# A change to a kernel

A Trainium2 kernel in raw Bass. Each change is traced through the code before it is run; then its result is given, and at the end why.

## The inputs

From the reference program:

~~~python
D_MODEL = 2048
BATCH = 1
SEQ = 512
DEPTH = 1
DEC_BATCH = 8
DEC_SEQ = 4
PAST_LEN = 4096
PAGE_SIZE = 128
S5_WIDTH = D_MODEL // 2
S5_GROUP = 16
S5_GROUPS = S5_WIDTH // S5_GROUP
S5_STATE = 64
DT_MIN = 1e-3
DT_MAX = 1e-1
POOL_WIDTH = D_MODEL // 2
POOL_WINDOWS = (2, 4, 8, 16)
POOL_GROUPS = len(POOL_WINDOWS)
POOL_GROUP_WIDTH = POOL_WIDTH // POOL_GROUPS
POOL_BUF = max(POOL_WINDOWS) - 1
IN_WIDTH = S5_WIDTH + POOL_WIDTH + 2 * D_MODEL
PEER_KEYS = 128
PEER_EXPERTS = PEER_KEYS * PEER_KEYS
PEER_HEADS = 8
PEER_QDIM = 256
PEER_HALF = PEER_QDIM // 2
PEER_TOPK = 16
PEER_BLOCK = 128
N_MOD = 6
EPS = 1e-6
kernel_name = "hybrid_s5_pool_peer_adaln_step"
~~~

The reference program's inputs, by name, type and shape:

~~~text
x_prompt: float32 [1, 512, 2048]
x_sample: float32 [8, 4, 2048]
state_s5_re: float32 [1, 8, 64, 64]
state_s5_im: float32 [1, 8, 64, 64]
state_pool: float32 [1, 8, 15, 1024]
c_prompt: float32 [1, 2048]
c_sample: float32 [8, 2048]
w_ada: float32 [1, 2048, 12288]
b_ada: float32 [1, 12288]
g_norm1: float32 [1, 2048]
g_norm2: float32 [1, 2048]
w_in: float32 [1, 2048, 6144]
s5_a_re: float32 [1, 64, 64]
s5_a_im: float32 [1, 64, 64]
s5_log_dt: float32 [1, 64]
s5_b_re: float32 [1, 64, 64, 16]
s5_b_im: float32 [1, 64, 64, 16]
s5_c_re: float32 [1, 64, 16, 64]
s5_c_im: float32 [1, 64, 16, 64]
s5_d: float32 [1, 1024]
w_glu: float32 [1, 1024, 1024]
b_glu: float32 [1, 1024]
w_pool: float32 [1, 4, 256, 256]
pool_scale: float32 [1, 1024]
w_proj_a: float32 [1, 1024, 2048]
w_proj_b: float32 [1, 1024, 2048]
w_out: float32 [1, 2048, 2048]
peer_wq: float32 [1, 2048, 2048]
peer_keys: float32 [1, 8, 2, 128, 128]
peer_u: float32 [1, 16384, 2048]
peer_v: float32 [1, 16384, 2048]
g_final: float32 [2048]
~~~

## The kernel

This version passes the check below. Parts that the changes do not touch are left out, as marked.

~~~python
import math
from contextlib import ExitStack, contextmanager
import numpy as np
import concourse.bass as bass
from concourse import mybir
F32 = mybir.dt.float32
U32 = mybir.dt.uint32
ALU = mybir.AluOpType
ACT = mybir.ActivationFunctionType
AX = mybir.AxisListType
P = 128
D = 2048
KD = D // P
T = 512
SEQS, STEPS = 8, 4
NS = SEQS * STEPS
N = T + NS
HALF = N // 2
ROWT = T // P + 1
W = D // 2
KW = W // P
G, GC, ST = 64, 16, 64
L = 64
CHUNKS = T // L
NB, NA = 4, 8
BUF = 15
WINDOWS = (2, 4, 8, 16)
MODS = 6 * KD
SH1, SC1, GT1, SH2, SC2, GT2 = (KD * i for i in range(6))
C9 = 1 + SEQS
HEADS, TOPK = 8, 16
SLOTS = HEADS * TOPK
EPS = 1e-6
LOW = -3.0e38
TWO_PI = (6.28125, 1.9350051879882812e-3, 3.019916e-7)
ROUND = 12582912.0
SLAB = 2048
RING = 0
HT = RING + 4 * SLAB
MG = HT + KD * N
UA = MG + KD * N
UB = UA + KW * N
E = UB + KW * N
BB = E + 7168
CT = BB + 2048
US = CT + 2048
PH = US + 512
MOD = PH + 4096
CON = MOD + MODS * C9
NCON = 128 + 16 + 64 + 32 + 1
BT = CON + NCON
VT = BT + MODS
CS = VT + 56
AB = CS + KD * C9
CR = AB + 64
HL = CR + 64
H0 = HL + 64
SS = H0 + 512
ARENA = SS + 64
X1 = UA
XN = X1 + ROWT * D
KT = PH
IX = PH + 2048
GT = IX + ROWT * SLOTS
TS = GT + ROWT * SLOTS
TI = TS + ROWT * 32
BJ = TI + ROWT * 32
S5_PAIR = 4 + 4 + KD
WQ_PAIR = S5_PAIR + 4 * (CHUNKS + 1) + 1 + 2 + 1 + 3 * KD + 2
SEMS = """consts_in c_in vec_in s5par_in h0_in c_zeroed c_weights_in b_weights_in x_in wpool_in pool_in keys_in
gfinal_in silu_done pair_full pair_free product_done acc_free ada_free staged h_ready y_done y_free act_step
dve_step dve_to_act act_to_dve mods_ready col_ready ua_ready ub_ready bb_ready s5_done y_ready z_ready
glu_ready pooled yb_ready ya_ready piece_done merged_ready out_ready rows_laid state_rows state_out x1_ready
idx_ready idx_staged u_used v_used act_ready gelu_ready w_ready diag_ready peer_free fin_in fin_sum fin_row
fin_out keys_laid expand_ready xn_ready dve_stood pool_stood""".split()
class Count:
    def __init__(self, start=0):
        self.n, self.i, self.per = start, None, 0
    def step(self, k=1):
        self.n += k
        return self.value()
    def value(self):
        return self.n if self.i is None else self.n + self.i * self.per
class Own:
    def __init__(self, eng, sem, start=0):
        self.eng, self.sem, self.count = eng, sem, Count(start)
    def did(self, instruction):
        instruction.then_inc(self.sem, 1)
        self.count.step()
    def settle(self):
        self.eng.wait_ge(self.sem, self.count.value())
    def then(self, instruction):
        self.did(instruction)
        self.settle()
@contextmanager
def loop(eng, times, *counts):
    starts = [c.n for c, _ in counts]
    with eng.Fori(0, times) as i:
        for c, per in counts:
            c.i, c.per = i, per
        yield i
    for k, ((c, per), n) in enumerate(zip(counts, starts)):
        assert c.n - n == per, (k, c.n - n, per)
        c.n, c.i = n + per * times, None
def bc(ap, axis, count):
    ap = ap.unsqueeze(axis)
    shape = list(ap.shape)
    shape[axis] = count
    return ap.to_broadcast(shape)
def at(start, n):
    return bass.ds(start, n)
def layer(nc, i_, o_):
    with ExitStack() as ctx:
        A = ctx.enter_context(nc.sbuf_tensor("arena", [P, ARENA], F32))
        ps = ctx.enter_context(nc.psum_tensor("banks", [P, 4096], F32))
        s = {n: ctx.enter_context(nc.semaphore(n)) for n in SEMS}
        ring_full = [ctx.enter_context(nc.semaphore(f"ring_full{j}")) for j in range(4)]
        u_full = [ctx.enter_context(nc.semaphore(f"u_full{j}")) for j in range(4)]
        v_full = [ctx.enter_context(nc.semaphore(f"v_full{j}")) for j in range(4)]
        def V(off, n):
            return A[:, off:off + n]
        def V3(off, a, b):
            return V(off, a * b).rearrange("p (a b) -> p a b", a=a)
        def V4(off, a, b, c):
            return V(off, a * b * c).rearrange("p (a b c) -> p a b c", a=a, b=b)
# ... lines 126 to 134 left out
        ACC, ADA, YB = (bank[0], bank[1]), bank[2], bank[7]
        PAIR = ((bank[3], bank[4]), (bank[5], bank[6]))
# ... lines 137 to 142 left out
        BBT = (V3(BB, NA, 128), V3(BB + 1024, NA, 128))
        CTT = (V3(CT, NA, 128), V3(CT + 1024, NA, 128))
        ustage = V3(US, NA, L)
        W1, W2, W3, W4 = (V(PH + 512 * j, 512) for j in range(4))
        HB = [(V(PH + 2048 + 1024 * j, 512), V(PH + 2560 + 1024 * j, 512)) for j in range(2)]
# ... lines 148 to 154 left out
        x1, xn = V3(X1, ROWT, D), V3(XN, ROWT, D)
        out_prompt_rows, out_sample_rows = V(PH + 1024, 1024), V(PH + 2048, 1024)
        piece = (V(PH, HALF), V(PH + HALF, HALF))
        sig = [V(PH + (2 + j) * HALF, HALF) for j in range(4)]
        keysT, keys_nat = V3(KT, 16, 128), V3(HT + 3648, 16, 128)
        ix, gates = V(IX, ROWT * SLOTS).bitcast(U32), V(GT, ROWT * SLOTS)
        qT = (V(HT, 544 + 96), V(HT + 640, 640))
        ubuf = [V(RING + D * j, D) for j in range(4)]
        vbuf = [V(HT + D * j, D) for j in range(4)]
        gfin, gt2P, gt2S, fin = (V(MG + D * j, D) for j in range(4))
        acts, wts = ([V(KT + 256 * q + 128 * j, 128) for j in range(2)] for q in range(2))
        diag = [V(KT + 512 + 128 * j, 128) for j in range(4)]
        ixS, gS = V(KT + 1024, 32).bitcast(U32), V(KT + 1056, 32)
        uix, vix = V(KT + 1088, 4).bitcast(U32), V(KT + 1092, 4).bitcast(U32)
        psum4 = [ps[:, 0:2048], ps[:, 2048:4096]]
        block = ctx.enter_context(nc.Block())
        @block.sync
        def _(sp):
            def blocks(name):
                return i_[name].rearrange("(k p) n -> p k n", p=P)
            w_in, w_ada, w_out, w_q = (blocks(n) for n in ("w_in", "w_ada", "w_out", "peer_wq"))
            w_glu, w_pa, w_pb = (blocks(n) for n in ("w_glu", "w_proj_a", "w_proj_b"))
            history = [None] * 4
            def load_rows():
                sp.dma_start(x1[:, 0:4, :], i_["x_prompt"].rearrange("b (t p) d -> (b p) t d", p=P)
                             ).then_inc(s["x_in"], 16)
                for r in range(4):
                    sp.dma_start(A[32 * r:32 * r + 32, X1 + 4 * D:X1 + 5 * D],
                                 i_["x_sample"].rearrange("s t d -> (s t) d")).then_inc(s["x_in"], 16)
            def laps(times, slots, base):
                total = sum(x[4] for x in slots)
                read = [sum(x[4] for x in slots[:j + 1]) for j in range(4)]
                def one(i, finished):
                    for j, (w, cols, m0, step, _) in enumerate(slots):
                        if finished[j] is not None:
                            sp.wait_ge(s["product_done"], finished[j])
                        sp.dma_start((slab16 if cols == 128 else slab8)[j],
                                     w[:, :, at((i * step + m0) * cols, cols)]).then_inc(ring_full[j], 16)
                one(0, history)
                if times > 1:
                    with sp.Fori(1, times) as i:
                        one(i, [i * total + (base - total + read[j]) for j in range(4)])
                for j in range(4):
                    history[j] = base + (times - 1) * total + read[j]
                return base + times * total
            def pairs(w, m0, mods, cols=128, products=2):
                return [(w, cols, m0, 2, products), (w_ada, 128, mods, 2, 1),
                        (w, cols, m0 + 1, 2, products), (w_ada, 128, mods + 1, 2, 1)]
            load_rows()
            b = laps(8, [(w_ada, 128, j, 4, 1) for j in range(4)], 0)
            b = laps(4, pairs(w_in, 0, GT1), b)
            b = laps(4, pairs(w_in, 8, GT1 + 8), b)
# ... lines 207 to 213 left out
            b = laps(4, pairs(w_pb, 0, SC2, 256, 4), b)
            b = laps(8, [(w_in, 128, 16, 2, 2), (w_ada, 128, SC2 + 8, 1, 1),
                         (w_in, 128, 17, 2, 2), (w_pa, 256, 0, 1, 4)], b)
            b = laps(1, pairs(w_out, 0, GT2), b)
            sp.wait_ge(s["merged_ready"], 1)
            load_rows()
            b = laps(7, pairs(w_out, 2, GT2 + 2), b)
            b = laps(4, [(w_q, 128, j, 4, 2) for j in range(4)], b)
            for t in range(ROWT):
                sp.wait_ge(s["fin_row"], t + 1)
                if t < 4:
                    sp.dma_start(o_["y_prompt"].rearrange("b (t p) d -> (b p) t d", p=P)[:, t, :], x1[:, t, :]
                                 ).then_inc(s["fin_out"], 16)
                else:
                    sp.dma_start(o_["y_sample"].rearrange("s t d -> (s t) d"), A[0:NS, X1 + 4 * D:X1 + 5 * D]
                                 ).then_inc(s["fin_out"], 16)
            sp.wait_ge(s["fin_out"], 16 * ROWT)
        @block.gpsimd
        def _(pool):
# ... lines 233 to 252 left out
            for k, name in enumerate(("s5_b_re", "s5_b_im")):
                dma(b_nat[k], i_[name].rearrange("(i g) q c -> (g q) i c", g=2)).then_inc(s["b_weights_in"], 16)
            pool.wait_ge(s["c_zeroed"], 1)
            for k, name in enumerate(("s5_c_re", "s5_c_im")):
                src = i_[name].rearrange("(a b g) c q -> b g c a q", b=NB, g=2)
# ... lines 258 to 261 left out
            dma(o_["new_pool_sample"][:, 0:BUF - STEPS, :], i_["state_pool"][:, STEPS:BUF, :]
                ).then_inc(s["state_out"], 16)
            pool.wait_ge(s["state_rows"], 1)
            for k, name in enumerate(("new_s5_re_prompt", "new_s5_im_prompt")):
                dma(o_[name].rearrange("(i g) q -> i (g q)", g=2), A[0:32, PH + 128 * k:PH + 128 * k + 128]
# ... lines 267 to 272 left out
            for q in range(SEQS):
                dma(o_["new_pool_sample"][q, BUF - STEPS:BUF, :],
                    out_sample_rows[STEPS * q:STEPS * q + STEPS, :]).then_inc(s["state_out"], 16)
            pool.wait_ge(s["state_out"], 16 * 16)
            pool.wait_ge(s["x1_ready"], 1)
            dma(keys_nat, i_["peer_keys"].rearrange("h k m d -> m (h k) d")).then_inc(s["keys_in"], 16)
            staged, used = Count(), {"u": Count(), "v": Count()}
            side = {"u": (i_["peer_u"], ubuf, uix, u_full, s["u_used"]),
                    "v": (i_["peer_v"], vbuf, vix, v_full, s["v_used"])}
            def gather(kind, r, column):
                table, buf, stage, full, freed = side[kind]
                pool.wait_ge(freed, used[kind].step())
                nc.gpsimd.tensor_copy(stage[:, r:r + 1], column).then_inc(s["idx_staged"], 1)
                pool.wait_ge(s["idx_staged"], staged.step())
                pool.sem_inc(s["pool_stood"], 1)
                nc.gpsimd.indirect_dma_start(
                    buf[r], None, table, bass.IndirectOffsetOnAxis(ap=stage[:, r:r + 1], axis=0),
                ).then_inc(full[r], 16)
            pool.wait_ge(s["idx_ready"], 1)
            dma(gfin, i_["g_final"].partition_broadcast(P)).then_inc(s["gfinal_in"], 16)
            with loop(pool, 32, (staged, 4), (used["u"], 4)) as i:
                for r in range(4):
                    gather("u", r, ix[:, at(i * 4 + r, 1)])
            with loop(pool, 96, (staged, 8), (used["u"], 4), (used["v"], 4)) as i:
                for r in range(4):
                    gather("u", r, ix[:, at(i * 4 + (128 + r), 1)])
                    gather("v", r, ix[:, at(i * 4 + r, 1)])
            with loop(pool, 8, (staged, 20), (used["u"], 4), (used["v"], 16)) as i:
                for r in range(4):
                    gather("u", r, ixS[:, at(i * 4 + r, 1)])
# ... lines 303 to 307 left out
        @block.tensor
        def _(pe):
            mm = nc.tensor.matmul
            pairs, lap = Count(), Count()
            acc, ada_, h_in, yfree = Count(), Count(), Count(), Count()
            pe.sem_inc(s["y_done"], 2)
            pe.sem_inc(s["v_used"], 4)
            def turn(items):
                pe.wait_ge(s["pair_free"], pairs.step())
                for out, in_ in items:
                    last = nc.tensor.transpose(out, in_, ident[0:in_.shape[0], 0:in_.shape[0]])
                last.then_inc(s["pair_full"], 1)
            def pair():
                return PAIR[pairs.n % 2]
            def arrived(j):
                pe.wait_ge(ring_full[j], lap.value() * 16 + 16)
            def product(weights, src, blocks, halves=(0, 1)):
                for h in halves:
                    pe.wait_ge(s["acc_free"], acc.step())
                    for n, (w, k) in enumerate(zip(weights, blocks)):
                        last = mm(ACC[h][:, 0:HALF], w, src[:, k, HALF * h:HALF * h + HALF],
                                  start=n == 0, stop=n == len(blocks) - 1)
                    last.then_inc(s["product_done"], 1)
            def main16(j, src, halves=(0, 1)):
                if 0 in halves:
                    arrived(j)
                product([slab16[j][:, k, :] for k in range(16)], src, range(16), halves)
            def main8(j, src):
                arrived(j)
                for m in range(2):
                    product([slab8[j][:, k, 128 * m:128 * m + 128] for k in range(8)], src, range(8))
            def ada(j):
                arrived(j)
                pe.wait_ge(s["ada_free"], ada_.step())
                for k in range(KD):
                    last = mm(ADA[:, 0:C9], slab16[j][:, k, :], cT[:, k, :], start=k == 0, stop=k == KD - 1)
                last.then_inc(s["product_done"], 1)
            pe.wait_ge(s["consts_in"], 16)
            pe.wait_ge(s["silu_done"], 1)
            X, Z = pair()
            turn([(X[:, C9 * k:C9 * k + C9], A[0:C9, c_rows + 128 * k:c_rows + 128 * k + 128]) for k in range(KD)])
            pe.wait_ge(s["vec_in"], 96)
            X, Z = pair()
# ... lines 351 to 353 left out
            X, Z = pair()
# ... lines 355 to 357 left out
            X, Z = pair()
# ... lines 359 to 365 left out
            for k in range(2):
                X, Z = pair()
                turn([((X, Z)[a // 4][:, 128 * (a % 4):128 * (a % 4) + 128], c_wide[k][:, a, :]) for a in range(NA)])
            pe.wait_ge(s["bb_ready"], 1)
            for k in range(2):
                X, Z = pair()
                turn([((X, Z)[a // 4][:, 128 * (a % 4):128 * (a % 4) + 128],
                       b_wide[k][:, 4 * a:4 * a + 4, :].rearrange("p a b -> p (a b)")) for a in range(NA)])
            def rows_to_columns(src):
                for k in range(KD):
                    X, Z = pair()
                    turn([(X[:, 128 * t:128 * t + 128] if t < 4 else Z[:, 0:128],
                           src[:, t, 128 * k:128 * k + 128]) for t in range(ROWT)])
            def columns_to_rows(src, wide):
                for k in range(KD):
                    X, Z = pair()
                    turn([(X[:, 128 * t:128 * t + 128], src[:, k, 128 * t:128 * t + 128]) for t in range(4)]
                         + [(Z[:, 0:128], wide[:, k, :])])
# ... lines 384 to 392 left out
            def s5_in(b, n):
                X, Z = pair()
                pe.wait_ge(s["pair_free"], pairs.step())
                for k, out in enumerate((X, Z)):
                    for a in range(NA):
                        last = mm(out[:, n * a:n * a + n], BBT[k][32 * b:32 * b + 32, a, :],
                                  ustage[32 * b:32 * b + 32, a, 0:n], start=True, stop=True)
                last.then_inc(s["pair_full"], 1)
            def s5_out(b, n):
                pe.wait_ge(s["h_ready"], h_in.step())
                if b == 0:
                    pe.wait_ge(s["y_free"], yfree.step())
                hr, hi = HB[b % 2]
                for a in range(NA):
                    out = YB[32 * b:32 * b + 32, n * a:n * a + n]
                    mm(out, CTT[0][:, a, 32 * b:32 * b + 32], hr[:, n * a:n * a + n], start=True, stop=False)
                    last = mm(out, CTT[1][:, a, 32 * b:32 * b + 32], hi[:, n * a:n * a + n], start=False, stop=True)
                last.then_inc(s["y_done"], 1)
            stages = Count()
            def chunk(after):
                for b in range(NB):
                    if b < NB - 1:
                        s5_in(b + 1, L)
                    else:
                        pe.wait_ge(s["staged"], stages.step())
                        s5_in(0, after)
                    main16(2 * (b // 2), hT, (b % 2,))
                    if b % 2:
                        ada(2 * (b // 2) + 1)
                    s5_out(b, L)
                lap.step()
            pe.wait_ge(s["staged"], stages.step())
            s5_in(0, L)
            with loop(pe, CHUNKS - 1, (lap, 1), (acc, 4), (ada_, 2), (pairs, 4), (h_in, 4), (yfree, 1), (stages, 1)):
# ... lines 427 to 433 left out
            X, Z = pair()
# ... lines 435 to 437 left out
            for c0, n in ((T - BUF, BUF), (T, NS)):
                X, Z = pair()
# ... lines 440 to 446 left out
            X, Z = pair()
# ... lines 448 to 480 left out
            pe.wait_ge(s["keys_in"], 16)
            for half in range(2):
                X, Z = pair()
                turn([((X, Z)[k // 4][:, 128 * (k % 4):128 * (k % 4) + 128], keys_nat[:, 8 * half + k, :])
                      for k in range(8)])
            pe.wait_ge(s["keys_laid"], 1)
            with loop(pe, 4, (lap, 1), (acc, 8), (pairs, 4)) as i:
                for j in range(4):
                    main16(j, mT)
                    X, Z = pair()
                    pe.wait_ge(s["pair_free"], pairs.step())
                    pe.wait_ge(s["acc_free"], acc.value() + 2)
                    for t in range(ROWT):
                        last = mm(X[:, 128 * t:128 * t + 128] if t < 4 else Z[:, 0:128],
                                  qT[j % 2][:, 128 * t:128 * t + 128],
                                  V(KT, 2048)[:, at((i * 4 + j) * 128, 128)], start=True, stop=True)
                    last.then_inc(s["pair_full"], 1)
                lap.step()
            pe.wait_ge(s["expand_ready"], 3)
            for q, rows in ((0, 128), (1, 128), (0, NS), (1, NS)):
                X, Z = pair()
                off = HT + (0 if rows == 128 else 2048)
                turn([((X, Z)[k // 4][0:rows, 128 * (k % 4):128 * (k % 4) + 128],
                       V(off + rows * (8 * q + k), rows)) for k in range(8)])
            vlap, dg = Count(), Count()
            for t in range(ROWT):
                rows = 128 if t < 4 else NS
                acc4 = psum4[t % 2]
                pe.wait_ge(s["peer_free"], t + 1)
                def slots(first, last_):
                    for r in range(4):
                        pe.wait_ge(s["diag_ready"], dg.step())
                        pe.wait_ge(v_full[r], vlap.value() * 16 + 16)
                        for n in range(4):
                            last = mm(acc4[0:rows, 512 * n:512 * n + 512], diag[r][:, 0:rows],
                                      vbuf[r][:, 512 * n:512 * n + 512],
                                      start=first and r == 0, stop=last_ and r == 3)
                        last.then_inc(s["v_used"], 1)
                    vlap.step()
                slots(True, False)
# ... lines 521 to 524 left out
        def _(act):
# ... lines 526 to 530 left out
            act.sem_inc(s["ada_free"], 1)
            def read(h, out, func, free=True, **kw):
                act.wait_ge(s["product_done"], product.step())
                fn(out, ACC[h][:, 0:HALF], func, **kw).then_inc(s["acc_free"], 1)
                acc.step()
            def ada(m):
                act.wait_ge(s["product_done"], product.step())
                fn(A[:, at(MOD + m * C9, C9)], ADA[:, 0:C9], ACT.Identity, bias=A[:, at(BT + m, 1)]
                   ).then_inc(s["ada_free"], 1)
                adas.step()
            def block_of(base, m):
                return [A[:, at(base + m * N + HALF * h, HALF)] for h in range(2)]
            def done(name, k=1):
                act.wait_ge(s["acc_free"], acc.value())
                act.sem_inc(s[name], k)
            def row_norms(src, junk):
                for t in range(ROWT):
                    own.then(fn(junk, src[:, t, :], ACT.Square, accum_out=ss[:, t:t + 1]))
                act.sem_inc(s["act_to_dve"], 1)
                act.wait_ge(s["dve_to_act"], from_dve.step())
                fn(rstd, rstd, ACT.Sqrt).then_inc(s["act_to_dve"], 1)
# ... lines 552 to 565 left out
            with loop(act, 8, (product, 4), (adas, 4)) as i:
                for j in range(4):
                    ada(i * 4 + j)
            act.wait_ge(s["ada_free"], adas.value())
            act.sem_inc(s["mods_ready"], 1)
            for base, m0, name in ((UA, 0, "ua_ready"), (UB, 8, "ub_ready")):
# ... lines 572 to 577 left out
                if name == "ua_ready":
                    fn(ustage, uaT[:, :, 0:L], ACT.Copy).then_inc(s["staged"], 1)
            pairs.n = S5_PAIR
            def chunk(c, last):
                for b in range(NB):
                    read(b % 2, block_of(MG, c * 2 + b // 2)[b % 2], ACT.Sigmoid)
                    if b % 2:
                        ada(c * 2 + (SH2 + b // 2))
                    if b == 2:
                        act.wait_ge(s["pair_full"], pairs.step(4))
                        if last:
                            fn(ustage[:, :, 0:NS], uaT[:, :, T:N], ACT.Copy).then_inc(s["staged"], 1)
                        else:
                            src = V(UA, KW * N).rearrange("p (a n) -> p a n", a=KW)
                            fn(ustage, src[:, :, at(c * L + L, L)], ACT.Copy).then_inc(s["staged"], 1)
            with loop(act, CHUNKS - 1, (product, 6), (acc, 4), (adas, 2), (pairs, 4)) as c:
                chunk(c, False)
# ... lines 595 to 605 left out
            def piece_out(h):
                act.wait_ge(s["piece_done"], pieces.step())
                read(h, piece[h], ACT.Copy)
# ... lines 609 to 614 left out
            with loop(act, 8, (product, 9), (acc, 8), (adas, 1), (pieces, 4)) as i:
                act.wait_ge(s["piece_done"], pieces.value() + 2)
                for j in range(2):
                    for h in range(2):
# ... lines 619 to 621 left out
                for _ in range(2):
                    for h in range(2):
                        piece_out(h)
            act.wait_ge(s["ada_free"], adas.value())
            with loop(act, 8, (product, 6), (acc, 4), (adas, 2)) as i:
                for j in range(2):
# ... lines 628 to 635 left out
                    ada(m + GT2)
            act.wait_ge(s["ada_free"], adas.value())
            done("out_ready")
            act.wait_ge(s["x1_ready"], 1)
            row_norms(x1, V(MG + D, D))
            pairs.n = WQ_PAIR - 1
            with loop(act, 4, (product, 8), (acc, 8), (pairs, 4)):
                for j in range(4):
                    act.wait_ge(s["pair_full"], pairs.value())
                    pairs.step()
                    read(0, qT[j % 2][:, 0:HALF], ACT.Copy)
# ... lines 647 to 651 left out
            act.wait_ge(s["dve_to_act"], from_dve.step())
            fn(V(HT + 4928, ROWT * SLOTS), V(HT + 4928, ROWT * SLOTS), ACT.Exp).then_inc(s["act_to_dve"], 1)
            vused = Count()
            for st in range(ROWT + 1):
                if st:
                    t, n = st - 1, (32 if st - 1 < 4 else 8)
                    w, rows, base = wts[t % 2], (128 if t < 4 else NS), (ident if t < 4 else fold)
                    act.wait_ge(s["w_ready"], t + 1)
                    with loop(act, n, (vused, 4)) as i:
                        for r in range(4):
                            act.wait_ge(s["v_used"], vused.step())
                            fn(diag[r][:, 0:rows], base, ACT.Copy, scale=w[:, at(i * 4 + r, 1)]
                               ).then_inc(s["diag_ready"], 1)
                if st < ROWT:
                    cols = 128 if st < 4 else 32
                    act.wait_ge(s["act_ready"], st + 1)
                    fn(wts[st % 2][:, 0:cols], acts[st % 2][:, 0:cols], ACT.Gelu).then_inc(s["gelu_ready"], 1)
                if st:
                    act.wait_ge(s["fin_in"], st)
                    fn(V(KT + 1153, 1), V(KT + 1152, 1), ACT.Sqrt).then_inc(s["fin_sum"], 1)
        @block.vector
        def _(dve):
            v = nc.vector
            tt, ts, cp = v.tensor_tensor, v.tensor_scalar, v.tensor_copy
            me = Own(dve, s["dve_step"])
            did, settle, then = me.did, me.settle, me.then
            pf = Own(dve, s["pair_free"], 2)
            full, acc = Count(), Count(2)
            dve.sem_inc(s["pair_free"], 2)
            dve.sem_inc(s["y_free"], 1)
            dve.sem_inc(s["piece_done"], 2)
            dve.sem_inc(s["u_used"], 4)
            from_act = Count()
            def take():
                X, Z = PAIR[full.n % 2]
                dve.wait_ge(s["pair_full"], full.step())
                return X, Z
            def signal(name):
                settle()
                pf.settle()
                dve.sem_inc(s[name], 1)
            def to_act():
                signal("dve_to_act")
            def act_back():
                dve.wait_ge(s["act_to_dve"], from_act.step())
# ... lines 697 to 704 left out
            X, _ = take()
            pf.did(cp(V(CS, KD * C9), X[:, 0:KD * C9]))
            signal("col_ready")
            X, Z = take()
# ... lines 709 to 711 left out
            X, _ = take()
# ... lines 713 to 717 left out
            X, Z = take()
# ... lines 719 to 777 left out
            def row_norms(src, dst):
                act_back()
                then(ts(ss, ss, 1.0 / D, EPS, ALU.mult, ALU.add))
                did(v.reciprocal(rstd, ss))
                to_act()
                act_back()
                for t in range(ROWT):
                    did(ts(dst[:, t, :], src[:, t, :], rstd[:, t:t + 1], None, ALU.mult))
                signal("xn_ready")
            row_norms(x1, x1)
            for k in range(2):
                X, Z = take()
                did(ts(V(CT + 1024 * k, 512), X, (1.0, -1.0)[k], None, ALU.mult))
                pf.did(ts(V(CT + 1024 * k + 512, 512), Z, (1.0, -1.0)[k], None, ALU.mult))
            for k in range(2):
                X, Z = take()
                did(cp(V(BB + 1024 * k, 512), X))
                pf.did(cp(V(BB + 1024 * k + 512, 512), Z))
            def modulate(base, dst, gain, sc, sh):
# ... lines 797 to 799 left out
                with loop(dve, 8, (full, 2), (pf.count, 2), (me.count, 2)) as i:
                    for j in range(2):
                        k = i * 2 + j
                        X, Z = take()
# ... lines 804 to 851 left out
            def carry(hr, hi, cr, ci, w, br, bi):
                did(tt(w[0], br, hr, ALU.mult))
                did(tt(w[1], bi, hi, ALU.mult))
                did(tt(w[2], br, hi, ALU.mult))
                did(tt(w[3], bi, hr, ALU.mult))
                settle()
                did(tt(cr, w[0], w[1], ALU.subtract))
                did(tt(ci, w[2], w[3], ALU.add))
                settle()
            def unit(b, sz, view, cos, sin, cf, cr, ci, first, save):
                X, Z = take()
# ... lines 863 to 894 left out
            def outputs(chunk_columns, n):
                did(tt(W1[:, 0:NA * n].rearrange("p (a n) -> p a n", a=NA), chunk_columns, bc(dT, 2, n), ALU.mult))
                settle()
                dve.wait_ge(s["y_done"], ylast.step(4))
                tt(chunk_columns, W1[:, 0:NA * n].rearrange("p (a n) -> p a n", a=NA),
                   YB[:, 0:NA * n].rearrange("p (a n) -> p a n", a=NA), ALU.add).then_inc(s["y_free"], 1)
                dve.wait_ge(s["y_free"], yout.step())
            ylast, yout = Count(2), Count(1)
            def chunk(before):
                carry(hlr, hli, crr, cri, [V(PH + 32 * j, 32) for j in range(4)], abr, abi)
                for b in range(NB):
                    col = slice(8 * b, 8 * b + 8)
                    unit(b, 512, lambda w: w, tabc[:, b].rearrange("p a t -> p (a t)"),
                         tabs[:, b].rearrange("p a t -> p (a t)"), coef[:, b].rearrange("p a t -> p (a t)"),
                         crr[:, col], cri[:, col],
                         lambda w: w.rearrange("p (a t) -> p a t", a=NA)[:, :, 0],
                         (hlr[:, col], hli[:, col],
                          lambda w: w.rearrange("p (a t) -> p a t", a=NA)[:, :, L - 1]))
                    if b == 0 and before is not None:
                        outputs(before, L)
# ... lines 915 to 920 left out
            def by_state(w):
                return w.rearrange("p (i q) -> p i q", q=SEQS)
# ... lines 923 to 935 left out
            outputs(uaT[:, :, T:N], NS)
            dve.wait_ge(s["y_free"], yout.value())
            dve.sem_inc(s["y_ready"], 1)
            signal("s5_done")
# ... lines 940 to 947 left out
            X, Z = take()
            did(cp(A[0:32, PH:PH + 256], X[0:32, 0:256]))
            pf.did(cp(V(PH + 256, 512), Z))
            for rows, dst in ((BUF, out_prompt_rows), (NS, out_sample_rows)):
                X, Z = take()
# ... lines 953 to 956 left out
            PA, PB = V3(PH, 2, T + BUF), V3(PH + 1054, 2, T + BUF)
# ... lines 958 to 973 left out
            EX = V(PH + 2108, 1216).rearrange("p (a q e) -> p a q e", a=KW, q=SEQS)
            EB = [V(PH + 3324 + 304 * j, 304).rearrange("p (a q e) -> p a q e", a=2, q=SEQS) for j in range(2)]
            X, Z = take()
# ... lines 977 to 996 left out
            acc.n = 2 + 2 * (8 + 8 + 16 + 8 + 8)
            def gated(m, h, gate=None):
                dst = A[:, at(m * N + (MG + HALF * h), HALF)]
                if gate is None:
                    dve.wait_ge(s["acc_free"], acc.step())
                    tt(dst, dst, piece[h], ALU.mult).then_inc(s["piece_done"], 1)
                else:
                    then(tt(piece[h], piece[h], gate, ALU.mult))
                    tt(dst, dst, piece[h], ALU.add).then_inc(s["piece_done"], 1)
# ... lines 1006 to 1009 left out
            with loop(dve, 8, (acc, 8), (me.count, 4)) as i:
                acc.step(4)
                for m in range(2):
                    for h in range(2):
                        dve.wait_ge(s["acc_free"], acc.step())
                        gated(i * 2 + m, h, sig[2 * m + h])
            dve.wait_ge(s["piece_done"], 2 + 64)
# ... lines 1017 to 1023 left out
            def rows_from_pairs(dst, op):
                with loop(dve, 8, (full, 2), (pf.count, 2), (me.count, 2)) as i:
                    for j in range(2):
                        X, Z = take()
# ... lines 1028 to 1043 left out
            for half in range(2):
                X, Z = take()
# ... lines 1046 to 1057 left out
            place = [V(HT + 3760 + 80 * j, 80) for j in range(2)]
            rest = V3(HT + 5280, ROWT, 256)
            hot = V(HT + 3920, 1280).rearrange("p (n a) -> p n a", a=16)
            ids = ix.rearrange("p (t n) -> p t n", t=ROWT)
            best = gates.rearrange("p (t n) -> p t n", t=ROWT)
            assert full.n == WQ_PAIR
            def top16(src, spare, score, index):
                def stand():
                    settle()
                    dve.sem_inc(s["dve_stood"], 1)
                stand()
                for t in range(ROWT):
                    did(v.max(score[t][:, 0:8], src[t]))
                stand()
                for t in range(ROWT):
                    did(v.max_index(index[t][:, 0:8], score[t][:, 0:8], src[t]))
                    did(v.match_replace(spare[t], score[t][:, 0:8], src[t], LOW))
                stand()
                for t in range(ROWT):
                    did(v.max(score[t][:, 8:16], spare[t]))
                stand()
                for t in range(ROWT):
                    did(v.max_index(index[t][:, 8:16], score[t][:, 8:16], spare[t]))
                stand()
            with loop(dve, 8, (full, 2), (pf.count, 2), (me.count, 93)) as hd:
                for half in range(2):
                    X, Z = take()
                    src = [X[:, 128 * t:128 * t + 128] for t in range(4)] + [Z[:, 0:128]]
                    top16(src, [S2[:, t, :] for t in range(ROWT)], [tsc[:, t, half, :] for t in range(ROWT)],
                          [tix[:, t, half, :] for t in range(ROWT)])
                    dve.sem_inc(s["pair_free"], 1)
                    pf.count.step()
                for t in range(ROWT):
                    did(tt(comb[:, t], bc(tsc[:, t, 0, :], 2, 16), bc(tsc[:, t, 1, :], 1, 16), ALU.add))
                did(cp(tif, tix))
                settle()
                sc = V(HT + 5200, 80).rearrange("p (t k) -> p t k", t=ROWT)
                flat = [comb[:, t].rearrange("p a b -> p (a b)") for t in range(ROWT)]
                top16(flat, [rest[:, t, :] for t in range(ROWT)], [sc[:, t, :] for t in range(ROWT)],
                      [bj3[:, t, :] for t in range(ROWT)])
                did(cp(best[:, :, at(hd * 16, 16)], sc))
                did(ts(half_i[0], bj, 4, None, ALU.logical_shift_right))
                did(ts(half_i[1], bj, 15, None, ALU.bitwise_and))
                settle()
                for k in range(2):
                    did(cp(half_f[k], half_i[k]))
                settle()
                for k in range(2):
                    then(tt(hot, bc(half_f[k], 2, 16), bc(iota16, 1, 80), ALU.is_equal))
                    then(tt(hot.rearrange("p (t k) a -> p t k a", t=ROWT),
                            hot.rearrange("p (t k) a -> p t k a", t=ROWT), bc(tif[:, :, k, :], 2, 16), ALU.mult))
                    then(v.tensor_reduce(place[k], hot, AX.X, ALU.add))
                did(v.scalar_tensor_tensor(out=ids[:, :, at(hd * 16, 16)],
                                           in0=place[0].rearrange("p (t k) -> p t k", t=ROWT), scalar=128.0,
                                           in1=place[1].rearrange("p (t k) -> p t k", t=ROWT),
                                           op0=ALU.mult, op1=ALU.add))
                settle()
            ex = V3(HT + 4928, ROWT * HEADS, 16)
            b3 = gates.rearrange("p (n k) -> p n k", k=16)
            did(tt(ex, b3, bc(b3[:, :, 0], 2, 16), ALU.subtract))
            to_act()
            did(cp(V(HT, D).rearrange("p (k n) -> p k n", k=KD), bc(mod[:, GT2:GT2 + KD, 0], 2, 128)))
            for q in range(SEQS):
                did(cp(V3(HT + D, KD, NS)[:, :, STEPS * q:STEPS * q + STEPS],
                       bc(mod[:, GT2:GT2 + KD, 1 + q], 2, STEPS)))
            signal("expand_ready")
            act_back()
            sums = V(HT + 5760, 40)
            then(v.tensor_reduce(sums, ex, AX.X, ALU.add))
            then(v.reciprocal(sums, sums))
            did(tt(b3, ex, bc(sums, 2, 16), ALU.mult))
            settle()
            for r in range(4):
# ... lines 1131 to 1134 left out
            for dst, rows in ((gt2P, 128), (gt2S, NS)):
                for q in range(2):
                    X, Z = take()
                    did(cp(dst[0:rows, 1024 * q:1024 * q + 512], X[0:rows, :]))
                    pf.did(cp(dst[0:rows, 1024 * q + 512:1024 * q + 1024], Z[0:rows, :]))
            pf.settle()
            dve.sem_inc(s["peer_free"], 2)
            ulap = Count()
            ms, root = V(KT + 1152, 1), V(KT + 1153, 1)
            done_v = 4
            for st in range(ROWT + 1):
                if st < ROWT:
                    a_, n = acts[st % 2], (32 if st < 4 else 8)
                    with loop(dve, n, (ulap, 1)) as i:
                        for r in range(4):
                            dve.wait_ge(u_full[r], ulap.value() * 16 + 16)
                            v.scalar_tensor_tensor(out=ubuf[r], in0=ubuf[r], scalar=1.0, in1=xn[:, st, :],
                                                   op0=ALU.mult, op1=ALU.mult, accum_out=a_[:, at(i * 4 + r, 1)]
                                                   ).then_inc(s["u_used"], 1)
                        ulap.step()
                    dve.wait_ge(s["u_used"], 4 + (128 * (st + 1) if st < 4 else 512 + 32))
                    dve.sem_inc(s["act_ready"], 1)
                    dve.wait_ge(s["gelu_ready"], st + 1)
                    w = wts[st % 2][:, 0:4 * n]
                    did(tt(w, w, gates[:, SLOTS * st:SLOTS * st + SLOTS] if st < 4 else gS, ALU.mult))
                    signal("w_ready")
                if st:
                    t = st - 1
                    rows, gt2 = (128, gt2P) if t < 4 else (NS, gt2S)
                    done_v += 128 if t < 4 else 32
                    dve.wait_ge(s["v_used"], done_v)
                    if t == 0:
                        dve.wait_ge(s["gfinal_in"], 16)
                    f, x = fin[0:rows], x1[0:rows, t, :]
                    then(tt(f, psum4[t % 2][0:rows, :], gt2[0:rows], ALU.mult))
                    dve.sem_inc(s["peer_free"], 1)
# ... lines 1171 to 1175 left out
                    dve.sem_inc(s["fin_in"], 1)
                    dve.wait_ge(s["fin_sum"], t + 1)
                    then(v.scalar_tensor_tensor(out=x, in0=x, scalar=root[0:rows], in1=gfin[0:rows],
                                                op0=ALU.mult, op1=ALU.mult))
                    dve.sem_inc(s["fin_row"], 1)
INPUTS = {
# ... lines 1182 to 1189 left out
OUTPUTS = {
# ... lines 1191 to 1194 left out
RETURNED = [(1, T, D), (SEQS, STEPS, D), (1, 1, G, ST), (1, 1, G, ST), (1, 1, BUF, W), (1, SEQS, G, ST),
            (1, SEQS, G, ST), (1, SEQS, BUF, W)]
def constants():
    c = np.zeros((P, NCON), np.float32)
    c[:, 0:128] = np.eye(P)
    c[:, 128:144] = np.arange(16)
    for g, w in enumerate(WINDOWS):
        c[:, 144 + 16 * g:160 + 16 * g] = w / np.minimum(np.arange(16) + 1, w)
    c[:, 208:240] = np.tile(np.eye(NS), (4, 1))
    c[:, 240] = math.pi / 2
    return c
def kernel(**inputs):
# ... lines 1207 to 1214 left out
    for name, a in arrays.items():
        ins[name] = nc.dram_tensor(name, a.shape, F32, kind="ExternalInput").ap()
    for name, shape in OUTPUTS.items():
        outs[name] = nc.dram_tensor(name, shape, F32, kind="ExternalOutput").ap()
# ... lines 1219 to 1222 left out
~~~

## The check

Each version is built for the chip and then run in the instruction-level simulator with its race detector on. The run must end, and the outputs must be finite and agree with the reference within bounds. A version can fail by a data race, a semaphore race, a deadlock, NaN or inf, wrong values, a read of memory that it has not written, or a refusal by the build. The simulator fills memory that was never written with NaN and refuses most reads of bytes that still belong to an earlier tile.

## Change 1, to the kernel above

~~~diff
--- before.py
+++ after.py
@@ -56,7 +56,9 @@
 HL = CR + 64
 H0 = HL + 64
 SS = H0 + 512
-ARENA = SS + 64
+AT = SS + 64
+UX = AT + 256
+ARENA = UX + 8
 X1 = UA
 XN = X1 + ROWT * D
 KT = PH
@@ -71,7 +73,7 @@
 gfinal_in silu_done pair_full pair_free product_done acc_free ada_free staged h_ready y_done y_free act_step
 dve_step dve_to_act act_to_dve mods_ready col_ready ua_ready ub_ready bb_ready s5_done y_ready z_ready
 glu_ready pooled yb_ready ya_ready piece_done merged_ready out_ready rows_laid state_rows state_out x1_ready
-idx_ready idx_staged u_used v_used act_ready gelu_ready w_ready diag_ready peer_free fin_in fin_sum fin_row
+head_ready idx_ready idx_staged u_used v_used act_ready gelu_ready w_ready diag_ready peer_free fin_in fin_sum fin_row
 fin_out keys_laid expand_ready xn_ready dve_stood pool_stood""".split()
 class Count:
     def __init__(self, start=0):
@@ -162,10 +164,11 @@
         ubuf = [V(RING + D * j, D) for j in range(4)]
         vbuf = [V(HT + D * j, D) for j in range(4)]
         gfin, gt2P, gt2S, fin = (V(MG + D * j, D) for j in range(4))
-        acts, wts = ([V(KT + 256 * q + 128 * j, 128) for j in range(2)] for q in range(2))
+        acts = [V(AT + 128 * j, 128) for j in range(2)]
+        wts = [V(KT + 256 + 128 * j, 128) for j in range(2)]
         diag = [V(KT + 512 + 128 * j, 128) for j in range(4)]
         ixS, gS = V(KT + 1024, 32).bitcast(U32), V(KT + 1056, 32)
-        uix, vix = V(KT + 1088, 4).bitcast(U32), V(KT + 1092, 4).bitcast(U32)
+        uix, vix = V(UX, 4).bitcast(U32), V(UX + 4, 4).bitcast(U32)
         psum4 = [ps[:, 0:2048], ps[:, 2048:4096]]
         block = ctx.enter_context(nc.Block())
         @block.sync
@@ -183,7 +186,7 @@
                                  i_["x_sample"].rearrange("s t d -> (s t) d")).then_inc(s["x_in"], 16)
             def laps(times, slots, base):
                 total = sum(x[4] for x in slots)
-                read = [sum(x[4] for x in slots[:j + 1]) for j in range(4)]
+                read = [sum(x[4] for x in slots[:j + 1]) for j in range(len(slots))]
                 def one(i, finished):
                     for j, (w, cols, m0, step, _) in enumerate(slots):
                         if finished[j] is not None:
@@ -193,9 +196,9 @@
                 one(0, history)
                 if times > 1:
                     with sp.Fori(1, times) as i:
-                        one(i, [i * total + (base - total + read[j]) for j in range(4)])
-                for j in range(4):
-                    history[j] = base + (times - 1) * total + read[j]
+                        one(i, [i * total + (base - total + r) for r in read])
+                for j, r in enumerate(read):
+                    history[j] = base + (times - 1) * total + r
                 return base + times * total
             def pairs(w, m0, mods, cols=128, products=2):
                 return [(w, cols, m0, 2, products), (w_ada, 128, mods, 2, 1),
@@ -218,7 +221,7 @@
             sp.wait_ge(s["merged_ready"], 1)
             load_rows()
             b = laps(7, pairs(w_out, 2, GT2 + 2), b)
-            b = laps(4, [(w_q, 128, j, 4, 2) for j in range(4)], b)
+            b = laps(8, [(w_q, 128, j, 2, 2) for j in range(2)], b)
             for t in range(ROWT):
                 sp.wait_ge(s["fin_row"], t + 1)
                 if t < 4:
@@ -288,11 +291,16 @@
                 nc.gpsimd.indirect_dma_start(
                     buf[r], None, table, bass.IndirectOffsetOnAxis(ap=stage[:, r:r + 1], axis=0),
                 ).then_inc(full[r], 16)
+            heads = Count()
+            with loop(pool, HEADS - 1, (staged, TOPK), (used["u"], TOPK), (heads, 1)) as hd:
+                pool.wait_ge(s["head_ready"], heads.step())
+                for k in range(TOPK):
+                    gather("u", 2 + k % 2, ix[:, at(hd * TOPK + k, 1)])
+            pool.wait_ge(s["head_ready"], heads.step())
+            for k in range(TOPK):
+                gather("u", k % 4, ix[:, SLOTS - TOPK + k:SLOTS - TOPK + k + 1])
             pool.wait_ge(s["idx_ready"], 1)
             dma(gfin, i_["g_final"].partition_broadcast(P)).then_inc(s["gfinal_in"], 16)
-            with loop(pool, 32, (staged, 4), (used["u"], 4)) as i:
-                for r in range(4):
-                    gather("u", r, ix[:, at(i * 4 + r, 1)])
             with loop(pool, 96, (staged, 8), (used["u"], 4), (used["v"], 4)) as i:
                 for r in range(4):
                     gather("u", r, ix[:, at(i * 4 + (128 + r), 1)])
@@ -311,7 +319,6 @@
             pairs, lap = Count(), Count()
             acc, ada_, h_in, yfree = Count(), Count(), Count(), Count()
             pe.sem_inc(s["y_done"], 2)
-            pe.sem_inc(s["v_used"], 4)
             def turn(items):
                 pe.wait_ge(s["pair_free"], pairs.step())
                 for out, in_ in items:
@@ -484,16 +491,16 @@
                 turn([((X, Z)[k // 4][:, 128 * (k % 4):128 * (k % 4) + 128], keys_nat[:, 8 * half + k, :])
                       for k in range(8)])
             pe.wait_ge(s["keys_laid"], 1)
-            with loop(pe, 4, (lap, 1), (acc, 8), (pairs, 4)) as i:
-                for j in range(4):
+            with loop(pe, 8, (lap, 1), (acc, 4), (pairs, 2)) as i:
+                for j in range(2):
                     main16(j, mT)
                     X, Z = pair()
                     pe.wait_ge(s["pair_free"], pairs.step())
                     pe.wait_ge(s["acc_free"], acc.value() + 2)
                     for t in range(ROWT):
                         last = mm(X[:, 128 * t:128 * t + 128] if t < 4 else Z[:, 0:128],
-                                  qT[j % 2][:, 128 * t:128 * t + 128],
-                                  V(KT, 2048)[:, at((i * 4 + j) * 128, 128)], start=True, stop=True)
+                                  qT[j][:, 128 * t:128 * t + 128],
+                                  V(KT, 2048)[:, at((i * 2 + j) * 128, 128)], start=True, stop=True)
                     last.then_inc(s["pair_full"], 1)
                 lap.step()
             pe.wait_ge(s["expand_ready"], 3)
@@ -502,6 +509,8 @@
                 off = HT + (0 if rows == 128 else 2048)
                 turn([((X, Z)[k // 4][0:rows, 128 * (k % 4):128 * (k % 4) + 128],
                        V(off + rows * (8 * q + k), rows)) for k in range(8)])
+            pe.wait_ge(s["pair_full"], pairs.value())
+            pe.sem_inc(s["v_used"], 4)
             vlap, dg = Count(), Count()
             for t in range(ROWT):
                 rows = 128 if t < 4 else NS
@@ -680,7 +689,7 @@
             dve.sem_inc(s["pair_free"], 2)
             dve.sem_inc(s["y_free"], 1)
             dve.sem_inc(s["piece_done"], 2)
-            dve.sem_inc(s["u_used"], 4)
+            dve.sem_inc(s["u_used"], 2)
             from_act = Count()
             def take():
                 X, Z = PAIR[full.n % 2]
@@ -1061,7 +1070,13 @@
             ids = ix.rearrange("p (t n) -> p t n", t=ROWT)
             best = gates.rearrange("p (t n) -> p t n", t=ROWT)
             assert full.n == WQ_PAIR
-            def top16(src, spare, score, index):
+            filled = [Count() for _ in range(4)]
+            def dot(r, t, column):
+                dve.wait_ge(u_full[r], filled[r].step(16))
+                v.scalar_tensor_tensor(out=ubuf[r], in0=ubuf[r], scalar=1.0, in1=xn[:, t, :],
+                                       op0=ALU.mult, op1=ALU.mult, accum_out=acts[t % 2][:, column]
+                                       ).then_inc(s["u_used"], 1)
+            def top16(src, spare, score, index, dots):
                 def stand():
                     settle()
                     dve.sem_inc(s["dve_stood"], 1)
@@ -1072,19 +1087,27 @@
                 for t in range(ROWT):
                     did(v.max_index(index[t][:, 0:8], score[t][:, 0:8], src[t]))
                     did(v.match_replace(spare[t], score[t][:, 0:8], src[t], LOW))
+                dots()
                 stand()
                 for t in range(ROWT):
                     did(v.max(score[t][:, 8:16], spare[t]))
                 stand()
                 for t in range(ROWT):
                     did(v.max_index(index[t][:, 8:16], score[t][:, 8:16], spare[t]))
+                dots()
                 stand()
-            with loop(dve, 8, (full, 2), (pf.count, 2), (me.count, 93)) as hd:
+            def head(hd, before):
+                turns = [0]
+                def dots():
+                    if before is not None:
+                        for r in range(2):
+                            dot(2 + r, 0, at(before * TOPK + (2 * turns[0] + r), 1))
+                        turns[0] += 1
                 for half in range(2):
                     X, Z = take()
                     src = [X[:, 128 * t:128 * t + 128] for t in range(4)] + [Z[:, 0:128]]
                     top16(src, [S2[:, t, :] for t in range(ROWT)], [tsc[:, t, half, :] for t in range(ROWT)],
-                          [tix[:, t, half, :] for t in range(ROWT)])
+                          [tix[:, t, half, :] for t in range(ROWT)], dots)
                     dve.sem_inc(s["pair_free"], 1)
                     pf.count.step()
                 for t in range(ROWT):
@@ -1094,7 +1117,7 @@
                 sc = V(HT + 5200, 80).rearrange("p (t k) -> p t k", t=ROWT)
                 flat = [comb[:, t].rearrange("p a b -> p (a b)") for t in range(ROWT)]
                 top16(flat, [rest[:, t, :] for t in range(ROWT)], [sc[:, t, :] for t in range(ROWT)],
-                      [bj3[:, t, :] for t in range(ROWT)])
+                      [bj3[:, t, :] for t in range(ROWT)], dots)
                 did(cp(best[:, :, at(hd * 16, 16)], sc))
                 did(ts(half_i[0], bj, 4, None, ALU.logical_shift_right))
                 did(ts(half_i[1], bj, 15, None, ALU.bitwise_and))
@@ -1103,6 +1126,7 @@
                     did(cp(half_f[k], half_i[k]))
                 settle()
                 for k in range(2):
+                    dots()
                     then(tt(hot, bc(half_f[k], 2, 16), bc(iota16, 1, 80), ALU.is_equal))
                     then(tt(hot.rearrange("p (t k) a -> p t k a", t=ROWT),
                             hot.rearrange("p (t k) a -> p t k a", t=ROWT), bc(tif[:, :, k, :], 2, 16), ALU.mult))
@@ -1112,6 +1136,12 @@
                                            in1=place[1].rearrange("p (t k) -> p t k", t=ROWT),
                                            op0=ALU.mult, op1=ALU.add))
                 settle()
+                dve.sem_inc(s["head_ready"], 1)
+            head(0, None)
+            with loop(dve, HEADS - 1, (full, 2), (pf.count, 2), (me.count, 93), (filled[2], 128), (filled[3], 128)
+                      ) as hd:
+                head(hd + 1, hd)
+            dve.sem_inc(s["u_used"], 2)
             ex = V3(HT + 4928, ROWT * HEADS, 16)
             b3 = gates.rearrange("p (n k) -> p n k", k=16)
             did(tt(ex, b3, bc(b3[:, :, 0], 2, 16), ALU.subtract))
@@ -1121,6 +1151,8 @@
                 did(cp(V3(HT + D, KD, NS)[:, :, STEPS * q:STEPS * q + STEPS],
                        bc(mod[:, GT2:GT2 + KD, 1 + q], 2, STEPS)))
             signal("expand_ready")
+            for k in range(TOPK):
+                dot(k % 4, 0, slice(SLOTS - TOPK + k, SLOTS - TOPK + k + 1))
             act_back()
             sums = V(HT + 5760, 40)
             then(v.tensor_reduce(sums, ex, AX.X, ALU.add))
@@ -1139,19 +1171,15 @@
                     pf.did(cp(dst[0:rows, 1024 * q + 512:1024 * q + 1024], Z[0:rows, :]))
             pf.settle()
             dve.sem_inc(s["peer_free"], 2)
-            ulap = Count()
             ms, root = V(KT + 1152, 1), V(KT + 1153, 1)
             done_v = 4
             for st in range(ROWT + 1):
                 if st < ROWT:
-                    a_, n = acts[st % 2], (32 if st < 4 else 8)
-                    with loop(dve, n, (ulap, 1)) as i:
-                        for r in range(4):
-                            dve.wait_ge(u_full[r], ulap.value() * 16 + 16)
-                            v.scalar_tensor_tensor(out=ubuf[r], in0=ubuf[r], scalar=1.0, in1=xn[:, st, :],
-                                                   op0=ALU.mult, op1=ALU.mult, accum_out=a_[:, at(i * 4 + r, 1)]
-                                                   ).then_inc(s["u_used"], 1)
-                        ulap.step()
+                    n = 32 if st < 4 else 8
+                    if st:
+                        with loop(dve, n, *((c, 16) for c in filled)) as i:
+                            for r in range(4):
+                                dot(r, st, at(i * 4 + r, 1))
                     dve.wait_ge(s["u_used"], 4 + (128 * (st + 1) if st < 4 else 512 + 32))
                     dve.sem_inc(s["act_ready"], 1)
                     dve.wait_ge(s["gelu_ready"], st + 1)
~~~

### Trace

1. The diff, in order.
 - Layout: `AT` (256 words) and `UX` (8 words) extend the arena past `SS`.
 - `SEMS`: adds `head_ready`.
 - `acts` moves from `KT` to `AT`, and `uix`/`vix` move to `UX`.
 - `laps` sizes `read` by `len(slots)`. The w_q laps become 8 laps over slabs 0 and 1.
 - Pool: the 32-trip u loop becomes 7 heads × 16 gathers on buffers 2, 3, then 16 gathers on buffers 0..3.
 - PE: the w_q loop is 8 × 2. The `v_used` credit of 4 moves behind a `pair_full` wait.
 - DVE: the `u_used` credit is 2 at the start and 2 after the heads. `dot`, `dots` and `head` are added, head 0 is peeled, 16 dots follow `expand_ready`, and stage 0 loses its dot loop.

2. Space. HT=8192, MG=16896, UA=25600, UB=29952, E=34304, BB=41472, CT=43520, US=45568, PH=46080, MOD=50176. CON=51040, BT=51281, VT=51377, CS=51433, AB=51577, CR=51641, HL=51705, H0=51769, SS=52281. AT=52345, UX=52601, ARENA=52609 words = 210436 bytes. The Trainium skill's SBUF page gives 224 KiB minus 16 KiB of DMA scratch, which is about 208 KiB. That leaves about 2,400 bytes.

3. Do the moved buffers collide with live data? `keysT` is KT..KT+2048 and PE reads it through every head. The old `acts` (KT+0) and `uix` (KT+1088) would have overlapped it. The new ones lie beyond SS+64. `wts` and `diag` stay in KT, but ACT writes them only after `act_ready`, which follows the last w_q pair. `xn` spans 35840..46080, clear of both.

4. Slab protocol. Slots give read=[2,4], total 4. Trip 0 waits on `history[0]`, `history[1]` from the w_out laps; trip i waits on base+(i-1)*4+2 or +4. PE runs two products per `main16`, four per lap, and `lap.step()` once per lap, so `arrived(0)` and `arrived(1)` wait 16 more each time, matching one load per ring. Columns (i*2+j)*128 cover 0..15, and keysT uses the same index. `acc` 4 and `pairs` 2 per trip satisfy the loop assertion. Bank parity is kept because 2 is even. ACT's 4 × 4 loop consumes the same 16 products-pairs in order, with `qT[j % 2]` equal to PE's `qT[j]`.

5. May gather 0 overwrite slab 2 while w_out weights are being read? Pool waits `head_ready` ≥ 1. DVE raises it after `take()` on w_q pairs, whose `pair_full` comes from matmuls issued after all w_out products. The TensorE page has matmuls complete in program order, and SP never loads slabs 2, 3 again. Closed by `pool.wait_ge(s["head_ready"], heads.step())`.

6. Counts over the heads. Gather g waits `u_used` ≥ g+1.
 - g=0,1 use the two credits.
 - g=2 (buffer 2) waits 3, so dot 0 is done.
 - g=17 (head 1, k=1, buffer 3) waits 18, so dot 15 is done, also buffer 3.
 - g=111 waits 112, so dot 109 is done.

 `dots()` runs twice in each of three `top16` calls and once per k: 8 calls, 16 dots, k=2*turn+r, which matches the pool's `2 + k % 2`. `filled[2]` and `filled[3]` each advance 8*16=128, as asserted. Stage column `uix[r]` is rewritten only after the dot that required its previous DMA.

7. The switch to four buffers. g=112 (buffer 0) waits 113, which the second-last loop dot can meet; does that protect slab 0? The separate wait `head_ready` ≥ 8 does, since head 7 has taken both final pairs, which follow the last w_q products. g=113 likewise. g=114 (buffer 2) needs 115: 2+112 plus the later credit. Does that credit race ahead of unfinished dots? `dve.sem_inc(s["u_used"], 2)` sits after `then(...)` and `settle()` on instructions issued behind the final dot. The PSUM page calls the VectorE queue strict FIFO, and those waits cover later work. g=116 waits 117: dot 112 on buffer 0. The total is 2+112+2+16=132, exactly `4 + 128 * (st + 1)` at st=0.

8. Can the new cycle stall? Head h+1 on DVE needs gathers of head h, whose indices were released by `head_ready` before it started. Each gather needs only a dot two earlier. Pool's last 12 gathers need dots placed after `expand_ready`; the first four of those need gathers 112..115, already credited. `act_back` comes later and ACT needs nothing from Pool there. `idx_ready` comes after the dots in the DVE stream; Pool waits it only after its gathers. No cycle.

9. Index data. Pool copies `ix[:, hd*16+k]`, inside t=0. DVE then writes columns (hd+1)*16 onward in each t block, so reads and writes are disjoint. Head h's write is settled before `head_ready`. `xn` rows: the WQ_PAIR sum includes 3*KD pairs before the heads, and `xn` is filled by lines left out. The assertion `full.n == WQ_PAIR` puts those takes earlier.

10. Accumulator columns. The dots write acts[0] columns 0..111, then 112..127, each once. ACT's Gelu reads them after the `u_used` wait and `act_ready`. The in-place `ubuf` write precedes the refill through the dot's own increment. Dots are legal: SBUF fp32 inputs, both at partition 0. They fall between `match_replace` and a stand, touching none of its operands.

11. v side. Previously the first v gather was held back by u dots that followed the gt2 takes. Now dots finish earlier, so could vbuf (HT..HT+8192) overwrite the expansion PE still transposes? PE waits `pair_full` ≥ `pairs.value()`, its own fourth transpose done, before giving 4 v credits. DVE's `ex` and `sums` in vbuf[2] are read before a `settle()`. The `idx_ready` signal itself is in left-out lines 1131 to 1134. ACT's vused and DVE's `done_v = 4` keep the same base.

12. Later stages: `filled` is 4*16 further in every buffer, then 16 per trip. g=128 (buffer 0) waits 129, so dot 124 is done, k=12, buffer 0. Stages 1..4 end at 4+640 wait 4+512+32=548: 132+3*128+32=548, equal.

13. Builder: `at((hd+1)*16,16)` and sixteen extra register-held columns lengthen the loop body. The Trainium skill does not state a register limit, and similar expressions already exist.

14. Weighing. No printed access is unordered, and every count meets its constant. The riskiest new access is the early gather into slabs still belonging to the ring; `head_ready`, raised after `settle()`, closes it, and the moved `v_used` credit closes the vbuf overlap. The forecast is that the version passes, with some residue for hidden lines and register pressure.

Verdict before the run: it passes the check (chance of passing: 85 in 100).

### Result

The version passed the check.

## Why change 1 passed

A near version failed with a data race:

~~~text
RaceCondition: Single-core race (core 0)
WRITE(arena) without proper synchronization with prior op READ(arena) which is PE instruction #6424, but this WRITE is only synchronized with PE instructions through #6423. The current op is SDMA packets on SWDGE queue 0 (qPoolDynamic) engines 0,1,2,3,4,5,6,7,8,9,10,11,12,13,14,15 (#181 on engine 0).
Prior Instruction I-3862 :  PE Matmult wait:S[pair_free]>=131 out=[dt.float32@banks_set+1536:[[4096, 128], [1, 128]]] in=[dt.float32@arena_set+51040:[[52609, 128], [1, 128]], dt.float32@arena_set+8192:[[52609, 128], [1, 128]]] start_tensor_calc=True stop_tensor_calc=True is_transpose=True tile_size=(128, 128) tile_position=(0, 0) 
[cut]
~~~

From that version to this one:

~~~diff
--- before.py
+++ after.py
@@ -320,5 +320,4 @@
             acc, ada_, h_in, yfree = Count(), Count(), Count(), Count()
             pe.sem_inc(s["y_done"], 2)
-            pe.sem_inc(s["v_used"], 4)
             def turn(items):
                 pe.wait_ge(s["pair_free"], pairs.step())
@@ -511,4 +510,6 @@
                 turn([((X, Z)[k // 4][0:rows, 128 * (k % 4):128 * (k % 4) + 128],
                        V(off + rows * (8 * q + k), rows)) for k in range(8)])
+            pe.wait_ge(s["pair_full"], pairs.value())
+            pe.sem_inc(s["v_used"], 4)
             vlap, dg = Count(), Count()
             for t in range(ROWT):
~~~

The fragile place is the first v gather. `vbuf[0]` starts at `HT`, where DVE lays out the gate expansion that PE transposes in the four turns after `expand_ready`.

In the kernel before the change, the first v gather stood behind a u gather waiting for `u_used` ≥ 129. That value needed dots issued after DVE's gt2 takes, so the transposes were done. Now the 16 dots of head 7 come before those takes and can supply the 129, so `u_used` no longer orders Pool behind PE.

The near version kept the old start credit `pe.sem_inc(s["v_used"], 4)`. Its message names a qPoolDynamic write against a PE transpose reading arena+8192, which is `HT`, into banks+1536, bank 3, with `pair_free` ≥ 131. WQ_PAIR is 114 and the w_q pairs add 16, so 131 is the first expansion turn. The gather is likely v gather 0.

The passing version issues the credit only after `pe.wait_ge(s["pair_full"], pairs.value())`. The increment of `pair_full` is attached to each turn's last transpose. By the Trainium skill's PSUM page such an update fires on completion, and by its TensorE page matmuls complete in order. The wait therefore covers all four turns before any v gather can meet `v_used` ≥ 1.

The trace in hindsight. The forecast was right, and step 11 decided it: it names the lost hold-back and the new `pair_full` wait.

Step 8, "Each gather needs only a dot two earlier", is false: gathers 116 to 127 need a dot four earlier (116 waits 117, dot 112).

Step 10, "They fall between `match_replace` and a stand", is false: of the 8 `dots()` calls per head, 3 do, 3 follow the second `max_index`, and 2 precede the `hot` compare.

Step 12, "end at 4+640", is false: the end is 4+512+32 = 548.

Steps 8, 9 and 11 leaned on left-out lines for `idx_ready` or the fill of `xn`. The pass settles for the simulator the register doubt of step 13, the space sum and the deadlock question. The chip was not run.

To carry over. When consumer work moves earlier and its semaphore also held back a DMA into a reused buffer, check what now orders that DMA behind the buffer's other readers. A start credit given as a bare `sem_inc` does not cover its engine's earlier matmuls or other compute unless a completion wait or an explicit drain stands before it.
